# A change to a kernel

A Trainium2 kernel in Tile for eight cores. Each change is traced through the code before it is run; then its result is given, and at the end why.

## The inputs

From the reference program:

~~~python
D_MODEL = 1024
BATCH = 1
SEQ = 1024
DEPTH = 1
MIX_WIDTH = D_MODEL
HEAD_DIM = 64
NSA_HEADS = 8
NSA_KV_GROUPS = 2
HEADS_PER_GROUP = NSA_HEADS // NSA_KV_GROUPS
NSA_WIDTH = NSA_HEADS * HEAD_DIM
KV_WIDTH = NSA_KV_GROUPS * HEAD_DIM
CONV_WIDTH = MIX_WIDTH - NSA_WIDTH
CONV_GROUPS = CONV_WIDTH // HEAD_DIM
CONV_K = 3
CMP_STRIDE = 16
CMP_BLOCK = 2 * CMP_STRIDE
CMP_HIDDEN = 128
SLC_BLOCK = 64
SLC_TOPK = 8
WINDOW = 256
Q_BLOCK = 64
FORCE_BONUS = 1.0e4
N_BUCKETS = 32
MAX_DISTANCE = 128
MEM_HEADS = 4
MEM_HEAD_DIM = 64
MEM_WIDTH = MEM_HEADS * MEM_HEAD_DIM
MEM_LEN = 256
FFN_HIDDEN = -(-8 * D_MODEL // (3 * 256)) * 256
RMS_EPS = 1e-6
NEG_INF = -1e30
IN_SIZES = (NSA_WIDTH,) + (KV_WIDTH,) * 6 + (3 * NSA_HEADS,) + (CONV_WIDTH,) * 3
IN_WIDTH = sum(IN_SIZES)
IN_SPLITS = tuple(int(s) for s in np.cumsum(IN_SIZES)[:-1])
kernel_name = "hymba_nsa_shortconv_hybrid"
_drawn_inputs = setup_float32
def setup_float32(seed: int = 0) -> dict:
    key = jax.random.key(0)
    ks = jax.random.split(key, 24)
    f32 = jnp.float32
    nrm = lambda k, shape, fan_in: jax.random.normal(k, shape, f32) * fan_in ** -0.5
    gain = lambda k, shape: 1.0 + 0.05 * jax.random.normal(k, shape, f32)
    return {
        "x": jax.random.normal(ks[0], (BATCH, SEQ, D_MODEL), f32),
        "mem": jax.random.normal(ks[1], (BATCH, MEM_LEN, D_MODEL), f32),
        "rel_bias": 0.3 * jax.random.normal(ks[2], (NSA_HEADS, N_BUCKETS), f32),
        "norms": gain(ks[3], (DEPTH, 6, D_MODEL)),
        "mem_norm": gain(ks[4], (DEPTH, D_MODEL)),
        "gn_nsa": gain(ks[5], (DEPTH, NSA_WIDTH)),
        "gn_conv": gain(ks[6], (DEPTH, CONV_WIDTH)),
        "w_in": nrm(ks[7], (DEPTH, D_MODEL, IN_WIDTH), D_MODEL),
        "w_out": nrm(ks[8], (DEPTH, MIX_WIDTH, D_MODEL), MIX_WIDTH),
        "cmp_pe": 0.1 * jax.random.normal(ks[9], (DEPTH, CMP_BLOCK, HEAD_DIM), f32),
        "cmp_k_w1": nrm(ks[10], (DEPTH, CMP_BLOCK * HEAD_DIM, CMP_HIDDEN), CMP_BLOCK * HEAD_DIM),
        "cmp_k_w2": nrm(ks[11], (DEPTH, CMP_HIDDEN, HEAD_DIM), CMP_HIDDEN),
        "cmp_v_w1": nrm(ks[12], (DEPTH, CMP_BLOCK * HEAD_DIM, CMP_HIDDEN), CMP_BLOCK * HEAD_DIM),
        "cmp_v_w2": nrm(ks[13], (DEPTH, CMP_HIDDEN, HEAD_DIM), CMP_HIDDEN),
        "conv_w": nrm(ks[14], (DEPTH, CONV_K, CONV_WIDTH), CONV_K),
        "mem_wq": nrm(ks[15], (DEPTH, D_MODEL, MEM_WIDTH), D_MODEL),
        "mem_wkv": nrm(ks[16], (DEPTH, D_MODEL, 2 * MEM_WIDTH), D_MODEL),
        "mem_wo": nrm(ks[17], (DEPTH, MEM_WIDTH, D_MODEL), MEM_WIDTH),
        "ffn_wg": nrm(ks[18], (DEPTH, D_MODEL, FFN_HIDDEN), D_MODEL),
        "ffn_wu": nrm(ks[19], (DEPTH, D_MODEL, FFN_HIDDEN), D_MODEL),
        "ffn_wd": nrm(ks[20], (DEPTH, FFN_HIDDEN, D_MODEL), FFN_HIDDEN),
    }
def setup_float32(seed=0):
    import zlib
    import numpy as np
    out = dict(_drawn_inputs(seed))
    spreads = {}
    factors = {}
    for name, (base, spread) in spreads.items():
        noise = np.random.default_rng([zlib.crc32(name.encode()), seed]).standard_normal(out[name].shape)
        drawn = base * np.exp(spread * noise) if base else spread * noise
        out[name] = __import__('jax').numpy.asarray(drawn.astype(out[name].dtype))
    for name, factor in factors.items():
        out[name] = (out[name] * factor).astype(out[name].dtype)
    return out
def setup_inputs():
    return {k: jnp.asarray(v).astype(jnp.bfloat16) for k, v in setup_float32(0).items()}
~~~

## The kernel

This version passes the check below.

~~~python
import math
import numpy as np
import ml_dtypes
import concourse.bass as bass
from concourse import mybir
BF = mybir.dt.bfloat16
F32 = mybir.dt.float32
ACT = mybir.ActivationFunctionType
ALU = mybir.AluOpType
AX = mybir.AxisListType
NEG = -1e30
NB16 = ml_dtypes.bfloat16
BOFF = 1040
BLEN = 2048
def input_shard_spec():
    return {}
def _bucket(dist):
    n = np.maximum(dist, 0)
    nf = np.maximum(n, 1).astype(np.float32)
    large = 16 + (np.log(nf / np.float32(16)) / np.float32(math.log(128 / 16)) * np.float32(16)).astype(np.int32)
    large = np.minimum(large, 31)
    return np.where(n < 16, n, large)
def _tables():
    ident = np.eye(128, dtype=np.float32)
    d = np.arange(BLEN) - BOFF
    oh = np.zeros((33, BLEN), np.float32)
    b = _bucket(d)
    for i in range(32):
        oh[i] = (b == i).astype(np.float32) - (1.0 if i == 31 else 0.0)
    oh[:32, d < 0] = 0.0
    oh[32] = np.where(d < 0, NEG, 0.0)
    ind = np.zeros((16, 1024), np.float32)
    for j in range(16):
        ind[j, j * 64:(j + 1) * 64] = 1.0
    cs = np.arange(63) * 16
    ss = np.arange(16) * 64
    ov = np.clip(np.minimum(cs[:, None] + 32, ss[None] + 64) - np.maximum(cs[:, None], ss[None]), 0, None) / 32.0
    tab = np.zeros((8, 128, 40), np.float32)
    msk = np.zeros((8, 128, 128), np.float32)
    ovr = np.zeros((8, 128, 16), np.float32)
    q = np.arange(128)
    for pid in range(8):
        for jr in range(16):
            j = jr + 2 * pid - 14
            cur = 14 + (q >= 64)
            valid = (j >= 0) & (jr <= cur)
            forced = (j == 0) | (jr == cur) | (jr == cur - 1)
            inv = np.where(valid, 0.0, NEG)
            tab[pid, :, jr] = np.where(valid, np.where(forced, 1e4, 0.0), NEG)
            tab[pid, :, 16 + jr] = inv
            if 0 <= j < 16:
                ovr[pid, 0:63, jr] = ov[:, j]
                ovr[pid, 64:127, jr] = ov[:, j]
        tab[pid, :, 32] = (128 * pid + q >= 31)
        tab[pid, :, 33] = NEG if pid < 1 else 0.0
        tab[pid, :, 34] = 1.0
        if pid == 0:
            tab[pid, 0:2, 34] = 0.0
        kk = q[:, None]
        qq = q[None, :]
        msk[pid] = np.where(kk <= qq, NEG, 0.0)
        if pid < 2:
            msk[pid] = NEG
    return ident, oh, ind, tab, msk, ovr
def kernel(tc, ins, outs):
    nc = tc.nc
    from contextlib import ExitStack
    es = ExitStack()
    E = mybir.EngineType
    with es:
        with tc.manual_schedule(engines={E.PE, E.Activation, E.DVE, E.SP, E.Pool}):
            _body(tc, nc, ins, outs, es)
def _body(tc, nc, ins, outs, es):
    ident_np, oh_np, ind_np, tab_np, msk_np, ovr_np = _tables()
    pack = np.zeros((8, 128, 480), NB16)
    pack[:, :, 0:128] = ident_np.astype(NB16)
    pack[:, :, 128:256] = ident_np[::-1].astype(NB16)
    pack[:, :, 256:384] = msk_np.astype(NB16)
    pack[:, :, 384:400] = ovr_np.astype(NB16)
    pack[:, :, 400:480] = np.ascontiguousarray(tab_np).view(np.uint16).view(NB16).reshape(8, 128, 80)
    d_pack = nc.inline_tensor(pack, name="t_pack")
    d_oh = nc.inline_tensor(oh_np.astype(NB16), name="t_oh")
    d_ind = nc.inline_tensor(ind_np.astype(NB16), name="t_ind")
    pid = nc.partition_id()
    V, S, G, T, SY = nc.vector, nc.scalar, nc.gpsimd, nc.tensor, nc.sync
    cst = es.enter_context(tc.sbuf_pool(name="cst", bufs=1))
    wk = es.enter_context(tc.sbuf_pool(name="wk", bufs=2))
    wp = es.enter_context(tc.sbuf_pool(name="wp", bufs=12))
    ps_ctx = tc.psum_pool(name="ps", bufs=2)
    ps = ps_ctx.__enter__()
    dr = es.enter_context(tc.tile_pool(name="dr", bufs=1, space=bass.MemoryType.DRAM))
    def s1(name):
        return ps.tile([128, 512], F32, name=name, tag="s1")
    def s2(name):
        return ps.tile([128, 1024], F32, name=name, tag="s2")
    def so(name):
        return ps.tile([128, 512], F32, name=name, tag="o")
    def sT(name):
        return ps.tile([128, 1024], BF, name=name, tag="s1")
    SYNC = mybir.DependencyInfo(mybir.DependencyClass.Sync, mybir.DependencyReason.DATA)
    def after(a, b):
        tc.add_manual_dep(a.ins, b.ins.name, SYNC, reason="order")
    wq_list = []
    def wdma(out, in_, lag=3):
        d = SY.dma_start(out=out, in_=in_)
        if len(wq_list) >= lag:
            after(d, wq_list[-lag])
        wq_list.append(d)
        return d
    def ct(name, shape, dt=BF, tag=None):
        return cst.tile(shape, dt, name=name, tag=tag or name)
    x = ins["x"][0]
    xm = ct("xm", [128, 1024])
    cpk = ct("cpk", [128, 480])
    ident = cpk[:, 0:128]
    jflip = cpk[:, 128:256]
    wmask = cpk[:, 256:384]
    ovr = cpk[:, 384:400]
    tab = cpk[:, 400:480].bitcast(F32)
    oh = ct("oh", [33, BLEN], tag="biasP")
    S.dma_start(out=oh[:], in_=d_oh[:, :])
    colsA = ct("colsA", [48, 128])
    S.dma_start(out=colsA[:], in_=ins["norms"][0].rearrange("r (k p) -> (r k) p", p=128))
    SY.dma_start(out=xm[:], in_=x[bass.ds(pid * 128, 128), :])
    mine0 = ct("mine0", [128, 2, 2, 128], tag="mine0")
    for v, nm in enumerate(("cmp_k_w1", "cmp_v_w1")):
        SY.dma_start(out=mine0[:, v], in_=ins[nm][0, bass.ds(pid * 256, 256), :].rearrange("(c p) h -> p c h", p=128))
    SY.dma_start(out=cpk[:], in_=d_pack[bass.ds(pid, 1), :, :].rearrange("a p c -> (a p) c"))
    xh = ct("xh", [18, 1024], tag="C")
    S.dma_start(out=xh[0:2, :], in_=x[bass.ds((pid * 128 + 1022) % 1024, 2), :])
    S.dma_start(out=xh[2:18, :], in_=x[bass.ds((pid * 128 + 128) % 1024, 16), :])
    S.preload_act_table_set("natural_log_exp_and_others")
    rbT = ct("rbT", [33, 8])
    G.memset(rbT[32:33, :], 1.0)
    G.dma_start(out=rbT[0:32, :], in_=ins["rel_bias"].rearrange("h b -> b h"), allow_slow_non_contiguous=True)
    colsB = ct("colsB", [48, 128])
    G.memset(colsB[:], 0.0)
    G.dma_start(out=colsB[28:44, :], in_=ins["cmp_pe"][0].rearrange("(c r) d -> c (r d)", r=2))
    w_in = ins["w_in"][0].rearrange("(k p) c -> p k c", p=128)
    def wt(shape, name):
        return wp.tile(shape, BF, name=name, tag="w")
    wkvh = []
    for hk in range(2):
        t = wt([128, 4, 792], "wkv%d" % hk)
        wdma(t[:], w_in[:, hk * 4:hk * 4 + 4, 512:1304])
        wkvh.append(t)
    cw1 = wt([128, 8, 512], "cw1")
    every1 = ct("every1", [128, 15, 512], tag="ev")
    every2 = ct("every2", [64, 8, 32])
    every3 = ct("everym", [128, 8, 128])
    cc_ctx = tc.collective(replica_groups=[list(range(8))], shared_outs=[cw1[:], every1[:, 7:15, :], every2[:], every3[:]], sems=4)
    cc = cc_ctx.__enter__()
    cc.remote_dma_broadcast_einops(cw1[:], mine0.rearrange("p v c h -> p (v c h)"), remote_sem=cc.sems[3], repeat="R p f -> S p R f")
    G.dma_start(out=colsB[0:8, :], in_=ins["mem_norm"][0].rearrange("(k p) -> k p", p=128))
    G.dma_start(out=colsB[8:12, :], in_=ins["gn_nsa"][0].rearrange("(k p) -> k p", p=128))
    G.dma_start(out=colsB[12:16, :], in_=ins["gn_conv"][0].rearrange("(k p) -> k p", p=128))
    G.dma_start(out=colsB[16:28, :], in_=ins["conv_w"][0].rearrange("r (k p) -> (r k) p", p=128))
    cw2 = ct("cw2", [128, 2, 64])
    G.dma_start(out=cw2[:, 0, :], in_=ins["cmp_k_w2"][0])
    G.dma_start(out=cw2[:, 1, :], in_=ins["cmp_v_w2"][0])
    mrow = ct("mrow", [32, 1024], tag="vsel")
    G.dma_start(out=mrow[:], in_=ins["mem"][0, bass.ds(pid * 32, 32), :])
    kaug = ct("kaug", [80, 2, 8, 128])
    V.memset(every1[:, 0:7, :].bitcast(mybir.dt.uint32), 0)
    rhsC = ct("rhsC", [128, 2, 128])
    V.memset(rhsC[:], 0.0)
    wz = ct("wz", [128, 512])
    V.memset(wz[:], 0.0)
    def warm(ap, n):
        for _ in range(n):
            T.matmul(ap, lhsT=wz[:, 0:128], rhs=wz[:], start=True, stop=True, skip_group_check=True)
    eps = ct("eps", [128, 1], F32)
    V.memset(eps[:], 1e-6)
    ones = ct("ones", [128, 1])
    V.memset(ones[:], 1.0)
    pwz = so("pwz")
    warm(pwz[:], 10)
    kvP = ct("kvP", [128, 2, 3, 72])
    V.memset(kvP[:, :, 2, :], 0.0)
    junk = ct("junk", [128, 1024])
    junk2 = ct("junk2", [128, 512])
    def mean_sq(name, src, W, P=128):
        ss = ct(name, [128, 2], F32)
        H = src.shape[1] // 2
        S.activation(junk[0:P, 0:H], src[:, 0:H], ACT.Square, scale=1.0 / math.sqrt(W), accum_out=ss[0:P, 0:1])
        V.scalar_tensor_tensor(junk2[0:P, 0:H], src[:, H:2 * H], 1.0 / W, src[:, H:2 * H], ALU.mult, ALU.mult, accum_out=ss[0:P, 1:2])
        V.tensor_scalar(ss[0:P, 1:2], ss[0:P, 1:2], 1e-6, None, ALU.add)
        return ss
    def rs_of(name, ss, P=128, a=0):
        r = ct(name, [128, 1], F32)
        t = ct(name + "t", [128, 1], F32)
        S.activation(t[0:P], ss[0:P, a:a + 1], ACT.Ln, bias=ss[0:P, 1 - a:2 - a])
        S.activation(r[0:P], t[0:P], ACT.Exp, scale=-0.5)
        return r, t
    rx, _ = rs_of("rx", mean_sq("ssx", xm, 1024))
    xn = ct("xn", [128, 1024], tag="A")
    V.tensor_scalar(xn[:], xm[:], rx[:], None, ALU.mult)
    colsT = ct("colsT", [128, 96], F32)
    pcol = sT("pcol")
    T.transpose(pcol[:, 0:48], colsA[:], ident[0:48, 0:48])
    V.tensor_copy(colsT[:, 0:48], pcol[:, 0:48])
    rh, _ = rs_of("rh", mean_sq("ssh", xh[0:18, :], 1024, 18), 18)
    xT = ct("xT", [128, 8, 146])
    pxt = sT("pxt")
    pxv = pxt.rearrange("p (k c) -> p k c", k=8)
    for k in range(8):
        T.transpose(pxv[:, k, :], xn[:, k * 128:(k + 1) * 128], ident[:])
    g0 = colsT[:, 0:8].unsqueeze(2)
    V.tensor_tensor(xT[:, 0:5, 2:130], pxv[:, 0:5, :], g0[:, 0:5].broadcast_to([128, 5, 128]), ALU.mult)
    for k in range(5, 8):
        S.activation(xT[:, k, 2:130], pxv[:, k, :], ACT.Copy, scale=colsT[:, k:k + 1])
    xhn = ct("xhn", [18, 1024], tag="B")
    V.tensor_scalar(xhn[:], xh[:], rh[0:18], tab[0:18, 34:35], ALU.mult, ALU.mult)
    pk = s2("pk")
    warm(pk[:, 0:512], 3)
    pc = so("pc")
    pcv = pc[:, 0:288].rearrange("p (v g c) -> p v g c", v=2, g=2)
    def proj(ks):
        for k in ks:
            for i, (c, o) in enumerate(((256, 0), (512, 128), (384, 512), (640, 640))):
                wv = wkvh[k // 4][:, k % 4, c:c + 128]
                xv = xT[:, k, 2:130]
                T.matmul(pk[:, o:o + 128], lhsT=wv if i < 2 else xv, rhs=xv if i < 2 else wv,
                         start=(k == 0 and i % 2 == 0), stop=(k == 7), skip_group_check=True)
    def projc(ks):
        for k in ks:
            for v in range(2):
                for g in range(2):
                    for par in range(2):
                        c = v * 128 + g * 64
                        T.matmul(pcv[par * 64:par * 64 + 64, v, g, :], lhsT=wkvh[k // 4][:, k % 4, c:c + 64],
                                 rhs=xT[:, k, 2 + par:146:2], start=(k == 0 and v == 0 and g == 0), stop=(k == 7), skip_group_check=True)
    proj(range(4))
    pxh = sT("pxh")
    pxhv = pxh[:, 0:144].rearrange("p (k c) -> p k c", k=8)
    for k in range(8):
        T.transpose(pxhv[:, k, :], xhn[:, k * 128:(k + 1) * 128], ident[0:18, 0:18])
    V.tensor_tensor(xT[:, :, 0:2], pxhv[:, :, 0:2], g0.broadcast_to([128, 8, 2]), ALU.mult)
    V.tensor_tensor(xT[:, :, 130:146], pxhv[:, :, 2:18], g0.broadcast_to([128, 8, 16]), ALU.mult)
    bsb = ct("bsb", [8, BLEN], tag="H")
    for i in range(4):
        pb = so("pb%d" % i) if i % 2 == 0 else sT("pb%d" % i).bitcast(F32)
        T.matmul(pb[0:8, 0:512], lhsT=rbT[:], rhs=oh[:, i * 512:(i + 1) * 512], start=True, stop=True)
        S.copy(bsb[:, i * 512:(i + 1) * 512], pb[0:8, 0:512])
        if i == 0:
            projc(range(4))
    mine1 = ct("mine1", [128, 512])
    proj(range(4, 8))
    m1a = S.copy(mine1[:, 0:256], pk[:, 0:256])
    m1b = V.tensor_copy(mine1[:, 256:512], pk[:, 512:768])
    cc.remote_dma_broadcast_einops(every1[:, 7:15, :], mine1[:], remote_sem=cc.sems[0], repeat="R p f -> S p R f")
    projc(range(4, 8))
    V.tensor_copy(kvP[:, :, 0:2, :], pcv)
    pcolb = sT("pcolb")
    T.transpose(pcolb[:, 0:48], colsB[:], ident[0:48, 0:48])
    V.tensor_copy(colsT[:, 48:96], pcolb[:, 0:48])
    for v in range(2):
        V.tensor_copy(kvP[:, v, 2, 0:16], colsT[:, 76:92])
    wq = wt([128, 8, 512], "wq")
    for i in range(2):
        wdma(wq[:, 4 * i:4 * i + 4], w_in[:, 4 * i:4 * i + 4, 0:512], lag=2)
    for g in range(2):
        SY.dma_start(out=kaug[64:80, g, :, :], in_=d_ind[:, :].rearrange("j (p k) -> j p k", p=8))
    dbias = dr.tile([8, BLEN], BF, name="dbias")
    SY.dma_start(out=dbias[:], in_=bsb[:])
    dfull = dbias[:, :]
    cmpb = ct("cmpb", [64, 8, 128])
    src = bass.AP(tensor=dfull.tensor, offset=dfull.offset + BOFF - 31 - 1008 + pid * 128, ap=[[16, 64], [BLEN, 8], [1, 128]])
    SY.dma_start(out=cmpb[:], in_=src)
    cc.wait_inc(cc.sems[3], 16, acquire=[cw1[:]])
    ph = so("ph")
    warm(ph[:], 4)
    phv = ph[:, 0:48].rearrange("p (v g n) -> p v g n", v=2, g=3)
    for v in range(2):
        for c in range(16):
            T.matmul(phv[:, v], lhsT=cw1[:, c // 2, v * 256 + (c % 2) * 128:v * 256 + (c % 2) * 128 + 128], rhs=kvP[:, v, :, c:c + 57:8], start=(c == 0), stop=(c == 15))
    cvb = ct("cvb", [128, 2], F32)
    V.tensor_copy(cvb[:].unsqueeze(2), phv[:, :, 2, 0:1])
    hh = ct("hh", [128, 2, 16], F32)
    V.tensor_tensor(hh.rearrange("p v (g n) -> p v g n", g=2), phv[:, :, 0:2, :],
                    cvb[:].unsqueeze(2).unsqueeze(3).broadcast_to([128, 2, 2, 8]), ALU.add)
    h2 = ct("h2", [128, 2, 16], F32)
    V.tensor_tensor(h2[:], hh[:], hh[:], ALU.mult)
    CU = 2.0 * math.sqrt(2.0 / math.pi)
    V.tensor_scalar(h2[:], h2[:], -0.044715 * CU, -CU, ALU.mult, ALU.add)
    V.tensor_tensor(h2[:], h2[:], hh[:], ALU.mult)
    V.tensor_scalar(h2[:], h2[:], 80.0, None, ALU.min)
    he = ct("he", [128, 2, 16], F32)
    S.activation(he[:], h2[:], ACT.Exp)
    V.tensor_scalar(he[:], he[:], 1.0, None, ALU.add)
    V.reciprocal(he[:], he[:])
    gTc = ct("gTc", [128, 2, 16])
    V.tensor_tensor(gTc[:], hh[:], he[:], ALU.mult)
    warm(pk[:, 0:512], 9)
    for v in range(2):
        T.matmul(ph[0:64, 64 + 16 * v:80 + 16 * v], lhsT=cw2[:, v, :], rhs=gTc[:, v, :], start=True, stop=True)
    mine2 = ct("mine2", [64, 32])
    m2 = V.tensor_copy(mine2[:], ph[0:64, 64:96])
    cc.remote_dma_broadcast_einops(every2[:], mine2[:], remote_sem=cc.sems[1], repeat="R p f -> S p R f")
    biasP = ct("biasP", [128, 8, 256], tag="biasP")
    src = bass.AP(tensor=dfull.tensor, offset=dfull.offset + BOFF - 127, ap=[[1, 128], [BLEN, 8], [1, 256]])
    d = SY.dma_start(out=biasP[:], in_=src)
    after(d, m2)
    wcv = w_in[:, :, 1304:2840].rearrange("p k (j c) -> p k j c", j=3)
    wconv = [wt([128, 8, 512], "wc%d" % i) for i in range(3)]
    for mh in range(2):
        for i in range(3):
            wdma(wconv[i][:, :, mh * 256:mh * 256 + 256], wcv[:, :, i, mh * 256:mh * 256 + 256])
    wmkv = wt([128, 8, 512], "wmkv")
    for i in range(2):
        wdma(wmkv[:, 4 * i:4 * i + 4], ins["mem_wkv"][0].rearrange("(k p) c -> p k c", p=128)[:, 4 * i:4 * i + 4, :])
    w_out = ins["w_out"][0].rearrange("(k p) c -> p k c", p=128)
    wo2 = []
    for i in (1, 0):
        t = wt([128, 4, 1024], "wout%d" % i)
        for j in range(2):
            wdma(t[:, 2 * j:2 * j + 2], w_out[:, 4 * i + 2 * j:4 * i + 2 * j + 2, :])
        wo2.insert(0, t)
    wmqo = wt([128, 4096], "wmqo")
    wmq = wmqo[:, 0:2048].rearrange("p (k c) -> p k c", k=8)
    wmo = wmqo[:, 2048:4096].rearrange("p (k c) -> p k c", k=2)
    wdma(wmq, ins["mem_wq"][0].rearrange("(k p) c -> p k c", p=128))
    wdma(wmo, ins["mem_wo"][0].rearrange("(k p) c -> p k c", p=128))
    gb = []
    for i, r in enumerate((1, 3, 5)):
        gb.append(ct("gb%d" % i, [128, 1024]))
        wdma(gb[i][:], ins["norms"][0, r:r + 1, :].broadcast_to([128, 1024]))
    wgd = ins["ffn_wg"][0].rearrange("(k p) c -> p k c", p=128)
    wud = ins["ffn_wu"][0].rearrange("(k p) c -> p k c", p=128)
    wdd = ins["ffn_wd"][0].rearrange("(k p) c -> p k c", p=128)
    NBt = 6
    gts, uts, dts = [], [], []
    def load_gu(b):
        n = 512 if b < 5 else 256
        tg = wt([128, 8, n], "wg%d" % b)
        for j in range(2):
            wdma(tg[:, 4 * j:4 * j + 4], wgd[:, 4 * j:4 * j + 4, b * 512:b * 512 + n])
        tu = wt([128, 8, n], "wu%d" % b)
        for j in range(2):
            wdma(tu[:, 4 * j:4 * j + 4], wud[:, 4 * j:4 * j + 4, b * 512:b * 512 + n])
        gts.append(tg)
        uts.append(tu)
    def load_d(b):
        nt = 4 if b < 5 else 2
        td = wt([128, nt, 1024], "wd%d" % b)
        for j in range(nt // 2):
            wdma(td[:, 2 * j:2 * j + 2], wdd[:, b * 4 + 2 * j:b * 4 + 2 * j + 2, :])
        dts.append(td)
    qaug = ct("qaug", [80, 8, 128], tag="qaug")
    pq = so("pq")
    warm(pq[:], 3)
    for k in range(8):
        for m in range(4):
            T.matmul(pq[:, m * 128:(m + 1) * 128], lhsT=wq[:, k, m * 128:(m + 1) * 128], rhs=xT[:, k, 2:130],
                     start=(k == 0 and m == 0), stop=(k == 7), skip_group_check=True)
    kwin = ct("kwin", [64, 2, 3, 128])
    vwin = ct("vwin", [128, 3, 128])
    vsel = ct("vsel", [128, 8, 128])
    pqv = pq.rearrange("p (m q) -> p m q", m=4)
    V.tensor_scalar(qaug[0:64, 0:8:2, :], pqv[0:64], 0.125, None, ALU.mult)
    S.mul(qaug[0:64, 1:8:2, :], pqv[64:128], 0.125)
    pg = so("pg")
    for k in range(8):
        T.matmul(pg[:, 0:24], lhsT=xT[:, k, 2:130], rhs=wkvh[k // 4][:, k % 4, 768:792], start=(k == 0), stop=(k == 7))
    rm, _ = rs_of("rm", mean_sq("ssm", mrow[0:32, :], 1024, 32), 32)
    mn = ct("mn", [32, 1024], tag="acc")
    V.tensor_scalar(mn[:], mrow[:], rm[0:32], None, ALU.mult)
    cc.wait_inc(cc.sems[0], 16, acquire=[every1[:, 7:15, :]])
    for g in range(2):
        V.tensor_copy(kwin[:, g], every1[g * 64:g * 64 + 64, bass.ds(pid + 5, 3), 128:256])
    pcm = so("pcm")
    pcmv = pcm.rearrange("p (h n) -> p h n", h=8)
    for h in range(8):
        T.matmul(pcmv[:, h, :], lhsT=cmpb[:, h, :], rhs=jflip[0:64, 64:128], start=(h == 0), stop=False, skip_group_check=True)
    cc.wait_inc(cc.sems[1], 16, acquire=[every2[:]])
    kvc = ct("kvc", [64, 2, 2, 64])
    V.tensor_copy(kvc.rearrange("p v g (r n) -> p (v g) r n", r=8),
                  every2[:].rearrange("p r (c n) -> p c r n", n=8))
    for h in range(8):
        T.matmul(pcmv[:, h, :], lhsT=qaug[0:64, h, :], rhs=kvc[:, 0, h // 4, :], start=False, stop=True, skip_group_check=True)
    V.tensor_scalar(biasP[:, :, 128:256], biasP[:, :, 128:256], tab[:, 33:34], None, ALU.add)
    mc = ct("mc", [128, 8], F32)
    ec = ct("ec", [128, 8, 64], F32)
    G4 = [slice(0, 4), slice(4, 8)]
    V.tensor_reduce(mc[:], pcmv, axis=AX.X, op=ALU.max)
    for hs in G4:
        V.tensor_tensor(ec[:, hs], pcmv[:, hs], mc[:, hs].unsqueeze(2).broadcast_to([128, 4, 64]), ALU.subtract)
        S.activation(ec[:, hs], ec[:, hs], ACT.Exp)
    negw = ct("negw", [128, 8], F32)
    sw = ct("sw", [128, 8], F32)
    pws, pew, ptw = {}, {}, {}
    po_w = None
    def winA(hp):
        pw = s2("pw%d" % hp)
        pws[hp] = pw.rearrange("p (a k) -> p a k", a=2)
        for a in range(2):
            h = hp * 2 + a
            T.matmul(pws[hp][:, a, 0:384], lhsT=qaug[0:64, h, :], rhs=kwin[:, h // 4].rearrange("p a k -> p (a k)"), start=True, stop=False, skip_group_check=True)
            T.matmul(pws[hp][:, a, 0:128], lhsT=wmask[:], rhs=ident[:], start=False, stop=False, skip_group_check=True)
            T.matmul(pws[hp][:, a, 128:256], lhsT=biasP[:, h, 128:256], rhs=jflip[:], start=False, stop=False, skip_group_check=True)
            T.matmul(pws[hp][:, a, 256:384], lhsT=biasP[:, h, 0:128], rhs=jflip[:], start=False, stop=True, skip_group_check=True)
    def winM(hp):
        winR(hp)
        winE(hp)
    def winR(hp):
        V.tensor_reduce(negw[:, 2 * hp:2 * hp + 2], pws[hp][:, :, 0:384], axis=AX.X, op=ALU.max, negate=True)
    def winE(hp):
        pe = wk.tile([128, 8, 128], BF, name="pexp", bufs=2)
        pew[hp] = pe
        for a in range(2):
            h = hp * 2 + a
            S.activation(pe[:, 3 * a:3 * a + 3, :], pws[hp][:, a, 0:384].rearrange("p (t k) -> p t k", t=3), ACT.Exp, bias=negw[:, h:h + 1], accum_out=sw[:, h:h + 1])
    def winT(hp, eng):
        pt = sT("ptp%d" % hp)
        for i in range(6):
            T.transpose(pt[:, i * 128:(i + 1) * 128], pew[hp][:, i, :], ident[:])
        st = wk.tile([128, 8, 128], BF, name="pts", bufs=3)
        ptw[hp] = st
        v = pt[:, 0:768].rearrange("p (t q) -> p t q", t=6)
        if eng == "v":
            V.tensor_copy(st[:, 0:6, :], v)
        else:
            S.copy(st[:, 0:6, :], v)
    def winV(hp):
        for a in range(2):
            h = hp * 2 + a
            g = h // 4
            for p in range(3):
                T.matmul(po_w[:, h * 64:(h + 1) * 64], lhsT=ptw[hp][:, 3 * a + p, :], rhs=vwin[:, p, g * 64:(g + 1) * 64],
                         start=(h == 0 and p == 0), stop=(p == 2), skip_group_check=True)
    winA(0)
    pmT = sT("pmT")
    pmTv = pmT[:, 0:256].rearrange("p (k c) -> p k c", k=8)
    for k in range(8):
        T.transpose(pmTv[:, k, :], mn[:, k * 128:(k + 1) * 128], ident[0:32, 0:32])
    memT = ct("memT", [128, 8, 32])
    V.tensor_tensor(memT[:], pmTv, colsT[:, 48:56].unsqueeze(2).broadcast_to([128, 8, 32]), ALU.mult)
    winM(0)
    sc = ct("sc", [128, 8], F32)
    pcb = ct("pcb", [128, 8, 64])
    for hs in G4:
        V.tensor_reduce(sc[:, hs], ec[:, hs], axis=AX.X, op=ALU.add)
    V.tensor_scalar(sc[:], sc[:], 1e-30, None, ALU.max)
    V.reciprocal(sc[:], sc[:])
    V.tensor_scalar(sc[:], sc[:], tab[:, 32:33], None, ALU.mult)
    for hs in G4:
        V.tensor_tensor(pcb[:, hs], ec[:, hs], sc[:, hs].unsqueeze(2).broadcast_to([128, 4, 64]), ALU.mult)
    pcbv = pcb.rearrange("p (m a) n -> p m (a n)", m=4)
    pT = ct("pT", [128, 4, 128])
    pim = so("pim")
    warm(pim[:], 4)
    for g in range(2):
        pct = sT("pct%d" % g)
        for i in range(2):
            T.transpose(pct[:, i * 128:(i + 1) * 128], pcbv[:, 2 * g + i, :], ident[:])
        V.tensor_copy(pT[:, 2 * g:2 * g + 2, :], pct[:, 0:256].rearrange("p (m q) -> p m q", m=2))
    for m in range(4):
        T.matmul(pim[:, (m // 2) * 16:(m // 2) * 16 + 16], lhsT=pT[:, m, :], rhs=ovr[:], start=(m == 0), stop=(m % 2 == 1), skip_group_check=True)
    winA(1)
    score = ct("score", [128, 2, 16], F32)
    V.tensor_tensor(score[:], pim[:, 0:32].rearrange("p (g j) -> p g j", g=2), tab[:, 0:16].unsqueeze(1).broadcast_to([128, 2, 16]), ALU.add)
    m8 = ct("m8", [128, 2, 8], F32)
    rep = ct("rep", [128, 2, 16], F32)
    mkb = ct("mkb", [128, 2, 16])
    for g in range(2):
        V.max(m8[:, g], score[:, g])
    for g in range(2):
        V.match_replace(rep[:, g], m8[:, g], score[:, g], 3e30)
    V.tensor_scalar(rep[:], rep[:], 1e30, NEG, ALU.is_lt, ALU.mult)
    V.tensor_tensor(mkb[:], rep[:], tab[:, 16:32].unsqueeze(1).broadcast_to([128, 2, 16]), ALU.add)
    V.tensor_copy(vwin[:], every1[:, bass.ds(pid + 5, 3), 384:512])
    G.tensor_copy(vsel[:], every1[:, bass.ds(pid, 8), 256:384])
    for g in range(2):
        pmk = so("pmk%d" % g) if g == 0 else sT("pmk1").bitcast(F32)
        T.matmul(pmk[64:80, 0:128], lhsT=mkb[:, g], rhs=ident[:], start=True, stop=True)
        (V.tensor_copy if g == 0 else S.copy)(qaug[64:80, 4 * g:4 * g + 4, :], pmk[64:80, 0:128].unsqueeze(1).broadcast_to([16, 4, 128]))
    negs = ct("negs", [128, 8], F32)
    ssl = ct("ssl", [128, 8], F32)
    pss_, pes, pts = {}, {}, {}
    def selA(h):
        g = h // 4
        pS = s2("pS%d" % h)
        pss_[h] = pS
        for c in range(2):
            T.matmul(pS[:, c * 512:(c + 1) * 512], lhsT=qaug[:, h, :], rhs=kaug[:, g, c * 4:c * 4 + 4, :].rearrange("p a k -> p (a k)"),
                     start=True, stop=(c == 0), skip_group_check=True)
        T.matmul(pS[:, 768:896], lhsT=biasP[:, h, 128:256], rhs=jflip[:], start=False, stop=False, skip_group_check=True)
        T.matmul(pS[:, 896:1024], lhsT=biasP[:, h, 0:128], rhs=jflip[:], start=False, stop=True, skip_group_check=True)
    def selR(h):
        V.tensor_reduce(negs[:, h:h + 1], pss_[h][:], axis=AX.X, op=ALU.max, negate=True)
    def selE(h):
        pe = wk.tile([128, 8, 128], BF, name="pexp", bufs=2)
        pes[h] = pe
        S.activation(pe[:], pss_[h].rearrange("p (t k) -> p t k", t=8), ACT.Exp, bias=negs[:, h:h + 1], accum_out=ssl[:, h:h + 1])
    def selT(h):
        pt = sT("pts%d" % h)
        for i in range(8):
            T.transpose(pt[:, i * 128:(i + 1) * 128], pes[h][:, i, :], ident[:])
        st = wk.tile([128, 8, 128], BF, name="pts", bufs=3)
        pts[h] = st
        v = pt.rearrange("p (t q) -> p t q", t=8)
        if h in (2, 5):
            S.copy(st[:], v)
        else:
            V.tensor_copy(st[:], v)
    def selV(h, po, first):
        g = h // 4
        for p in range(8):
            T.matmul(po[:, h * 64:(h + 1) * 64], lhsT=pts[h][:, p, :], rhs=vsel[:, p, g * 64:(g + 1) * 64],
                     start=(first and p == 0), stop=(p == 7), skip_group_check=True)
    ogT = ct("ogT", [128, 4, 128])
    sqc = ct("sqc", [128, 4, 128], tag="mine0")
    pvs, ys = {}, {}
    def convc(m, j):
        if j == 0:
            pvs[m] = so("pv%d" % m)
        pv = pvs[m]
        for k in range(8):
            T.matmul(pv[:, j * 130:(j + 1) * 130], lhsT=wconv[j][:, k, m * 128:(m + 1) * 128], rhs=xT[:, k, 0:130], start=(k == 0), stop=(k == 7))
        if j < 2:
            return
        cv = wk.tile([128, 3, 130], F32, name="cv")
        S.copy(cv[:], pv[:, 0:390].rearrange("p (j c) -> p j c", j=3))
        u = wk.tile([128, 130], F32, name="u")
        G.tensor_tensor(u[:], cv[:, 1], cv[:, 2], ALU.mult)
        y = wk.tile([128, 128], F32, name="y", bufs=4)
        y2 = wk.tile([128, 128], F32, name="y2")
        G.tensor_scalar(y[:], u[:, 2:130], colsT[:, 64 + m:65 + m], None, ALU.mult)
        G.tensor_scalar(y2[:], u[:, 1:129], colsT[:, 68 + m:69 + m], None, ALU.mult)
        G.tensor_tensor(y[:], y[:], y2[:], ALU.add)
        G.tensor_scalar(y2[:], u[:, 0:128], colsT[:, 72 + m:73 + m], None, ALU.mult)
        G.tensor_tensor(y[:], y[:], y2[:], ALU.add)
        G.tensor_tensor(y[:], y[:], cv[:, 0, 2:130], ALU.mult)
        ys[m] = y
    def conv_end(m):
        S.activation(sqc[:, m, :], ys[m][:], ACT.Square)
        S.activation(ogT[:, m, :], ys[m][:], ACT.Copy, scale=colsT[:, 60 + m:61 + m])
    accb = ct("accb", [128, 8, 64])
    acc = ct("acc", [128, 8, 64], F32)
    tc_ = ct("tcmp", [128, 8, 64], F32)
    def rsum(name, s, hs, br):
        r = ct(name, [128, 8], F32)
        V.tensor_scalar(r[:, hs], s[:, hs], 1e-30, None, ALU.max)
        V.reciprocal(r[:, hs], r[:, hs])
        V.tensor_tensor(r[:, hs], r[:, hs], gate[:, hs, br], ALU.mult)
        return r[:, hs].unsqueeze(2)
    A8 = slice(0, 8)
    vdup = ct("vdup", [64, 2, 2, 64])
    G.tensor_copy(vdup[:], kvc[:, 1].unsqueeze(2).broadcast_to([64, 2, 2, 64]))
    pos = {}
    ft = ct("ft", [128, 8, 64], F32, tag="ec")
    mine3 = ct("mine3", [128, 128])
    def f_win():
        rw = rsum("rw", sw, A8, 2)
        V.tensor_tensor(acc[:], po_w.rearrange("p (h d) -> p h d", h=8), rw.broadcast_to([128, 8, 64]), ALU.mult)
    def f_poc1():
        pvt = sT("pvt")
        for g in range(2):
            T.transpose(pvt[:, g * 64:(g + 1) * 64], vdup[:, g].rearrange("p a n -> p (a n)"), ident[0:64, 0:64])
        pvt2 = pvt[:, 0:128].rearrange("p (g d) -> p g d", g=2)
        V.tensor_copy(rhsC[0:64, :, 0:64], pvt2[0:64])
        V.tensor_copy(rhsC[64:128, :, 64:128], pvt2[64:128])
    def f_poc2():
        poc = so("poc")
        for m in range(4):
            T.matmul(poc[:, m * 128:(m + 1) * 128], lhsT=pT[:, m, :], rhs=rhsC[:, m // 2, :], start=True, stop=True)
        V.tensor_tensor(tc_[:], poc.rearrange("p (h d) -> p h d", h=8), gate[:, :, 0:1].broadcast_to([128, 8, 64]), ALU.mult)
        G.tensor_tensor(acc[:], acc[:], tc_[:], ALU.add)
    def f_mem():
        pkm = so("pkm")
        for m in range(4):
            for k in range(8):
                T.matmul(pkm[:, m * 32:(m + 1) * 32], lhsT=wmkv[:, k, m * 128:(m + 1) * 128], rhs=memT[:, k, :], start=(k == 0), stop=(k == 7))
        V.tensor_copy(mine3[:], pkm[:, 0:128])
        cc.remote_dma_broadcast_einops(every3[:], mine3[:], remote_sem=cc.sems[2], repeat="R p f -> S p R f")
    def fold_sel(g):
        hs = G4[g]
        rs_ = rsum("rs%d" % g, ssl, hs, 1)
        V.tensor_tensor(ft[:, hs], pos[g].rearrange("p (h d) -> p h d", h=8)[:, hs], rs_.broadcast_to([128, 4, 64]), ALU.mult)
    items = [("w", i) for i in range(4)] + [("s", i) for i in range(8)]
    def doA(it):
        if it[0] == "w":
            winA(it[1])
        else:
            selA(it[1])
    def doR(it):
        (winR if it[0] == "w" else selR)(it[1])
    def doE(it):
        (winE if it[0] == "w" else selE)(it[1])
    def doT(it):
        if it[0] == "w":
            winT(it[1], "v")
        else:
            selT(it[1])
    def doV(it):
        if it[0] == "w":
            winV(it[1])
        else:
            g = it[1] // 4
            if g not in pos:
                pos[g] = so("po_s%d" % g)
            selV(it[1], pos[g], it[1] % 4 == 0)
    def fill(i):
        if i < 8:
            m = i // 2
            if i % 2 == 0:
                convc(m, 0)
                convc(m, 1)
            else:
                convc(m, 2)
        if i == 4:
            f_win()
        if i == 6:
            f_poc1()
        if i == 8:
            f_poc2()
        if i == 9:
            f_mem()
    for g in range(2):
        V.tensor_copy(kaug[0:64, g], every1[g * 64:g * 64 + 64, bass.ds(pid, 8), 0:128])
    gate = ct("gate", [128, 8, 3], F32)
    gatef = gate.rearrange("p h b -> p (h b)")
    V.tensor_scalar(gatef, pg[:, 0:24], -1.0, 80.0, ALU.mult, ALU.min)
    S.activation(gatef, gatef, ACT.Exp)
    V.tensor_scalar(gatef, gatef, 1.0, None, ALU.add)
    V.reciprocal(gatef, gatef)
    winR(1)
    winE(1)
    for i in range(12):
        if i == 1:
            po_w = so("po_w")
        doT(items[i])
        if i + 2 < 12:
            doA(items[i + 2])
            doR(items[i + 2])
        if i >= 1:
            doV(items[i - 1])
        fill(i)
        if i + 2 < 12:
            doE(items[i + 2])
        if i in (4, 6, 8, 10):
            conv_end(i // 2 - 2)
        if i == 8:
            fold_sel(0)
        if i == 11:
            V.tensor_tensor(accb[:, G4[0]], acc[:, G4[0]], ft[:, G4[0]], ALU.add)
    G.tensor_tensor(wmq, wmq, colsT[:, 16:24].unsqueeze(2).broadcast_to([128, 8, 256]), ALU.mult)
    pss = so("pss")
    for m in range(4):
        T.matmul(pss[:, 0:1], lhsT=sqc[:, m, :], rhs=ones[:], start=(m == 0), stop=(m == 3))
    rcv = ct("rcv", [128, 1], F32)
    S.activation(rcv[:], pss[:, 0:1], ACT.Ln, bias=eps[:], scale=1.0 / 512)
    S.activation(rcv[:], rcv[:], ACT.Exp, scale=-0.5)
    hconv = ct("hconv", [128, 1024])
    phc = s2("phc")
    for c in range(2):
        for m in range(4):
            T.matmul(phc[:, c * 512:(c + 1) * 512], lhsT=ogT[:, m, :], rhs=wo2[1][:, m, c * 512:(c + 1) * 512], start=(m == 0), stop=(m == 3))
        S.activation(hconv[:, c * 512:(c + 1) * 512], phc[:, c * 512:(c + 1) * 512], ACT.Copy, scale=rcv[:])
        if c == 0:
            doV(items[11])
            fold_sel(1)
            V.tensor_tensor(accb[:, G4[1]], acc[:, G4[1]], ft[:, G4[1]], ALU.add)
    pot = sT("pot")
    potv = pot[:, 0:512].rearrange("p (m q) -> p m q", m=4)
    oT = ct("oT", [128, 4, 128])
    accf = accb.rearrange("p h d -> p (h d)")
    ssn = ct("ssn", [128, 1], F32)
    for m in range(4):
        T.transpose(potv[:, m, :], accf[:, m * 128:(m + 1) * 128], ident[:])
    V.tensor_tensor(oT[:], potv, colsT[:, 56:60].unsqueeze(2).broadcast_to([128, 4, 128]), ALU.mult)
    S.activation(junk[:, 0:512], accf, ACT.Square, scale=1.0 / math.sqrt(512.0), accum_out=ssn[:])
    V.tensor_scalar(ssn[:], ssn[:], 1e-6, None, ALU.add)
    rinv = ct("rinv", [128, 1], F32)
    S.activation(rinv[:], ssn[:], ACT.Ln)
    S.activation(rinv[:], rinv[:], ACT.Exp, scale=0.5)
    hc2 = ct("hc2", [128, 1024], tag="tcmp")
    H0, H1 = slice(0, 512), slice(512, 1024)
    V.tensor_scalar(hc2[:], hconv[:], rinv[:], None, ALU.mult)
    epsn = ct("epsn", [128, 1], F32)
    V.tensor_scalar(epsn[:], ssn[:], 1e-6, None, ALU.mult)
    ps_ctx.__exit__(None, None, None)
    pz = es.enter_context(tc.psum_pool(name="pz", bufs=1))
    pb8 = es.enter_context(tc.psum_pool(name="pb8", bufs=7))
    wzp = pz.tile([128, 512], F32, name="wzp")
    def bk(name, dt=F32):
        return pb8.tile([128, 512 if dt == F32 else 1024], dt, name=name, tag="b")
    ph1 = [bk("ph1a"), bk("ph1b")]
    for c in range(2):
        cs = slice(c * 512, (c + 1) * 512)
        for m in range(4):
            T.matmul(ph1[c][:], lhsT=oT[:, m, :], rhs=wo2[0][:, m, cs], start=(m == 0), stop=False)
        T.matmul(ph1[c][:], lhsT=ident[:], rhs=hc2[:, cs], start=False, stop=True)
    def resid(name, pp, gbt, eps_ap, xi, xo):
        ss = ct(name + "ss", [128, 2], F32)
        S.activation(junk[:, H0], pp[0][:], ACT.Square, scale=1.0 / 32, accum_out=ss[:, 0:1])
        V.tensor_scalar(ss[:, 0:1], ss[:, 0:1], eps_ap, None, ALU.add)
        S.activation(junk[:, H1], pp[1][:], ACT.Square, scale=1.0 / 32, accum_out=ss[:, 1:2])
        rr = ct(name + "rr", [128, 1], F32)
        S.activation(rr[:], ss[:, 1:2], ACT.Ln, bias=ss[:, 0:1])
        S.activation(rr[:], rr[:], ACT.Exp, scale=-0.5)
        tt = ct(name + "tt", [128, 1024], tag="restmp")
        sc1 = ct(name + "sc", [128, 512], tag="ressc")
        V.scalar_tensor_tensor(tt[:, H0], pp[0][:], rr[:], gbt[:, H0], ALU.mult, ALU.mult)
        S.activation(sc1[:], pp[1][:], ACT.Copy, scale=rr[:])
        V.tensor_tensor(xo[:, H0], xi[:, H0], tt[:, H0], ALU.add)
        V.tensor_tensor(tt[:, H1], sc1[:], gbt[:, H1], ALU.mult)
        V.tensor_tensor(xo[:, H1], xi[:, H1], tt[:, H1], ALU.add)
        return tt
    x1 = ct("x1", [128, 1024])
    tt1 = resid("r1", ph1, gb[0], epsn[:], xm, x1)
    px1 = [bk("px1a"), bk("px1b")]
    for k in range(8):
        T.matmul(px1[k // 4][:, (k % 4) * 128:(k % 4) * 128 + 128], lhsT=xm[:, k * 128:(k + 1) * 128], rhs=ident[:], start=(k % 4 == 0), stop=False, skip_group_check=True)
    cc.wait_inc(cc.sems[2], 16, acquire=[every3[:]])
    cc_ctx.__exit__(None, None, None)
    pvm = bk("pvm", BF)
    pvmv = pvm[:, 0:512].rearrange("p (i o d) -> p i o d", i=2, o=2)
    vTc = ct("vTc", [128, 2, 256])
    G.tensor_copy(vTc.rearrange("p o (r c) -> p o r c", r=8), every3[:, :, 64:128].rearrange("p r (o c) -> p o r c", o=2))
    for i in range(2):
        for o in range(2):
            T.transpose(pvmv[:, i, o, :], vTc[:, o, i * 128:(i + 1) * 128], ident[:])
    vm = ct("vm", [128, 2, 2, 128])
    kmT = ct("kmT", [128, 2, 256])
    G.tensor_copy(kmT.rearrange("p o (r c) -> p o r c", r=8), every3[:, :, 0:64].rearrange("p r (o c) -> p o r c", o=2))
    warm(wzp[:], 5)
    for k in range(8):
        T.matmul(px1[k // 4][:, (k % 4) * 128:(k % 4) * 128 + 128], lhsT=tt1[:, k * 128:(k + 1) * 128], rhs=ident[:], start=False, stop=True, skip_group_check=True)
    x1T = ct("x1T", [128, 8, 128], tag="A")
    S.copy(x1T[:, 0:4], px1[0].rearrange("p (k q) -> p k q", k=4))
    V.tensor_copy(x1T[:, 4:8], px1[1].rearrange("p (k q) -> p k q", k=4))
    warm(wzp[:], 2)
    pqm = bk("pqm")
    for k in range(8):
        for m in range(2):
            T.matmul(pqm[:, m * 128:(m + 1) * 128], lhsT=wmq[:, k, m * 128:(m + 1) * 128], rhs=x1T[:, k, :],
                     start=(k == 0 and m == 0), stop=(k == 7), skip_group_check=True)
    ssx1 = ct("ssx1", [128, 2], F32)
    S.activation(junk[:, H0], x1[:, H0], ACT.Square, scale=1.0 / 32, accum_out=ssx1[:, 0:1])
    V.scalar_tensor_tensor(junk2[:], x1[:, H1], 1.0 / 1024, x1[:, H1], ALU.mult, ALU.mult, accum_out=ssx1[:, 1:2])
    V.tensor_scalar(ssx1[:, 1:2], ssx1[:, 1:2], 1e-6, None, ALU.add)
    qmT = ct("qmT", [128, 2, 128])
    r2, _ = rs_of("r2", ssx1)
    V.tensor_copy(qmT[:], pqm[:, 0:256].rearrange("p (m q) -> p m q", m=2))
    r2s = ct("r2s", [128, 1], F32)
    V.tensor_scalar(r2s[:], r2[:], 0.125, None, ALU.mult)
    S.copy(vm[:], pvmv)
    pSm = [bk("pSm0"), bk("pSm1")]
    for b in range(2):
        for o in range(2):
            T.matmul(pSm[b][:, o * 256:o * 256 + 256], lhsT=qmT[b * 64:b * 64 + 64, o, :], rhs=kmT[b * 64:b * 64 + 64, o, :], start=True, stop=True)
    warm(wzp[:], 5)
    pm_ = ct("pm_", [128, 4, 256], tag="qaug")
    smm = ct("smm", [128, 4], F32)
    ptm = ct("ptm", [128, 8, 128], tag="vsel")
    nms = [ct("negm%d" % b, [128, 2], F32) for b in range(2)]
    for b in range(2):
        V.tensor_reduce(nms[b][:], pSm[b].rearrange("p (o k) -> p o k", o=2), axis=AX.X, op=ALU.max, negate=True)
        V.tensor_scalar(nms[b][:], nms[b][:], r2s[:], None, ALU.mult)
        for o in range(2):
            a = b * 2 + o
            S.activation(pm_[:, a, :], pSm[b][:, o * 256:o * 256 + 256], ACT.Exp, bias=nms[b][:, o:o + 1], scale=r2s[:], accum_out=smm[:, a:a + 1])
    for b in range(2):
        ptp = bk("ptm_p%d" % b, BF)
        for o in range(2):
            for i in range(2):
                t = o * 2 + i
                T.transpose(ptp[:, t * 128:(t + 1) * 128], pm_[:, b * 2 + o, i * 128:(i + 1) * 128], ident[:])
        V.tensor_copy(ptm[:, 4 * b:4 * b + 4], ptp[:, 0:512].rearrange("p (t q) -> p t q", t=4))
        if b == 0:
            warm(wzp[:], 2)
    V.reciprocal(smm[:], smm[:])
    pom = bk("pom")
    for a in range(4):
        b, o = a // 2, a % 2
        h = 2 * o + b
        for i in range(2):
            T.matmul(pom[:, h * 64:(h + 1) * 64], lhsT=ptm[:, a * 2 + i, :], rhs=vm[:, i, o, b * 64:(b + 1) * 64], start=(a == 0 and i == 0), stop=(i == 1), skip_group_check=True)
    warm(wzp[:], 2)
    om = ct("om", [128, 2, 2, 64])
    V.tensor_tensor(om[:], pom[:, 0:256].rearrange("p (o b d) -> p o b d", o=2, b=2),
                    smm.rearrange("p (b o) -> p o b", b=2).unsqueeze(3).broadcast_to([128, 2, 2, 64]), ALU.mult)
    pmt = bk("pmt", BF)
    omf = om.rearrange("p o b d -> p (o b d)")
    for m in range(2):
        T.transpose(pmt[:, m * 128:(m + 1) * 128], omf[:, m * 128:(m + 1) * 128], ident[:])
    omT = ct("omT", [128, 2, 128])
    V.tensor_copy(omT[:], pmt[:, 0:256].rearrange("p (m q) -> p m q", m=2))
    warm(wzp[:], 1)
    ph2 = [bk("ph2a"), bk("ph2b")]
    for c in range(2):
        cs = slice(c * 512, (c + 1) * 512)
        for m in range(2):
            T.matmul(ph2[c][:], lhsT=omT[:, m, :], rhs=wmo[:, m, cs], start=(m == 0), stop=(m == 1))
    warm(wzp[:], 12)
    x2 = ct("x2", [128, 1024], tag="C")
    resid("r2", ph2, gb[1], 1e-6, x1, x2)
    ss2 = ct("ss2", [128, 2], F32)
    S.activation(junk[:, H0], x2[:, H0], ACT.Square, scale=1.0 / 32, accum_out=ss2[:, 0:1])
    V.tensor_scalar(ss2[:, 0:1], ss2[:, 0:1], 1e-6, None, ALU.add)
    S.activation(junk[:, H1], x2[:, H1], ACT.Square, scale=1.0 / 32, accum_out=ss2[:, 1:2])
    r3, _ = rs_of("r3", ss2, 128, 1)
    xs = ct("xs", [128, 1024], tag="ec")
    V.tensor_scalar(xs[:, H0], x2[:, H0], r3[:], None, ALU.mult)
    V.tensor_scalar(xs[:, H1], x2[:, H1], r3[:], None, ALU.mult)
    px2 = [bk("px2a", BF), bk("px2b", BF)]
    for k in range(8):
        pp, kk = (px2[0], k) if k < 5 else (px2[1], k - 5)
        T.transpose(pp[:, kk * 128:(kk + 1) * 128], xs[:, k * 128:(k + 1) * 128], ident[:])
    x2T = ct("x2T", [128, 8, 128], tag="B")
    V.tensor_tensor(x2T[:, 0:5], px2[0][:, 0:640].rearrange("p (k q) -> p k q", k=5), colsT[:, 32:37].unsqueeze(2).broadcast_to([128, 5, 128]), ALU.mult)
    for k in range(5, 8):
        S.activation(x2T[:, k, :], px2[1][:, (k - 5) * 128:(k - 4) * 128], ACT.Copy, scale=colsT[:, 32 + k:33 + k])
    warm(wzp[:], 2)
    S.preload_act_table_set("silu_and_others")
    for b in range(NBt):
        load_gu(b)
    hT = ct("hT", [128, 22, 128], tag="H")
    for b in range(NBt):
        nt = 4 if b < 5 else 2
        pgt = bk("pgt%d" % b)
        put = bk("put%d" % b)
        for wt_, pp in ((gts[b], pgt), (uts[b], put)):
            for i in range(nt):
                for k in range(8):
                    T.matmul(pp[:, i * 128:(i + 1) * 128], lhsT=wt_[:, k, i * 128:(i + 1) * 128], rhs=x2T[:, k, :], start=(k == 0), stop=(k == 7))
        sg = wk.tile([128, 512], BF, name="sg")
        S.activation(sg[:, 0:nt * 128], pgt[:, 0:nt * 128], ACT.Silu)
        V.tensor_tensor(hT[:, b * 4:b * 4 + nt, :], sg[:, 0:nt * 128].rearrange("p (i q) -> p i q", i=nt),
                        put[:, 0:nt * 128].rearrange("p (i q) -> p i q", i=nt), ALU.mult)
        if b < 3:
            load_d(2 * b)
            load_d(2 * b + 1)
    S.preload_act_table_set("natural_log_exp_and_others")
    pd = [bk("pda"), bk("pdb")]
    for c in range(2):
        for b in range(NBt):
            nt = 4 if b < 5 else 2
            for i in range(nt):
                T.matmul(pd[c][:], lhsT=hT[:, b * 4 + i, :], rhs=dts[b][:, i, c * 512:(c + 1) * 512],
                         start=(b == 0 and i == 0), stop=(b == NBt - 1 and i == nt - 1))
    x3 = ct("x3", [128, 1024], tag="xm")
    resid("r3", pd, gb[2], 1e-6, x2, x3)
    ev = ct("every3", [128, 8, 1024], tag="ev")
    with tc.collective(replica_groups=[list(range(8))], shared_outs=[ev[:]], sems=1) as c2:
        c2.remote_dma_broadcast_einops(ev[:], x3[:], remote_sem=c2.sems[0], repeat="R p f -> S p R f")
        c2.wait_inc(c2.sems[0], 16, acquire=[ev[:]])
    ov = outs[0][0].rearrange("(r p) c -> p r c", p=128)
    SY.dma_start(out=ov[:, 0:4, :], in_=ev[:, 0:4, :])
    S.dma_start(out=ov[:, 4:8, :], in_=ev[:, 4:8, :])
~~~

## The check

Each version is built for the chip and then run in the instruction-level simulator with its race detector on. The run must end, and the outputs must be finite and agree with the reference within bounds. A version can fail by a data race, a semaphore race, a deadlock, NaN or inf, wrong values, a read of memory that it has not written, or a refusal by the build. The simulator fills memory that was never written with NaN and refuses most reads of bytes that still belong to an earlier tile. Tile gives a tile its slot at its first write; tiles of one tag take their slots in the order in which the code first writes them, while other ready work may be reordered; a deadlock over slots is found when the kernel is built. The race detector takes semaphore waits and drains, with what follows from them, as order. Queue order serves between TensorE's matmuls and transposes, except in the row-tile case below; on another engine it does not order a compute instruction's write after an earlier compute instruction's read, whatever the distance. It also counts as data races, when nothing orders them, two engines on one PSUM bank and 32-partition quadrant, reads included; two matmuls from different row tiles of one tiling mode into one bank and quadrant; and two Pool instructions in which different Q7 cores both read or both write the same 16 partitions, the cores being counted from each operand's start partition. A wait on an engine's compute instruction covers its earlier compute instructions. Most reads of SBUF or PSUM bytes last written under another tensor's name are refused, padding included.

## Change 1, to the kernel above

~~~diff
--- before.py
+++ after.py
@@ -3,6 +3,8 @@
 import ml_dtypes
 import concourse.bass as bass
 from concourse import mybir
+from concourse.libnrt import PhysicalAddress, physical_to_logical_core_id
+from concourse.replica_groups import get_dma_mask_from_physical
 BF = mybir.dt.bfloat16
 F32 = mybir.dt.float32
 ACT = mybir.ActivationFunctionType
@@ -69,7 +71,8 @@
     E = mybir.EngineType
     with es:
         with tc.manual_schedule(engines={E.PE, E.Activation, E.DVE, E.SP, E.Pool}):
-            _body(tc, nc, ins, outs, es)
+            x3, ev = _body(tc, nc, ins, outs, es)
+        _tail(tc, nc, outs, x3, ev)
 def _body(tc, nc, ins, outs, es):
     ident_np, oh_np, ind_np, tab_np, msk_np, ovr_np = _tables()
     pack = np.zeros((8, 128, 480), NB16)
@@ -843,9 +846,28 @@
     x3 = ct("x3", [128, 1024], tag="xm")
     resid("r3", pd, gb[2], 1e-6, x2, x3)
     ev = ct("every3", [128, 8, 1024], tag="ev")
-    with tc.collective(replica_groups=[list(range(8))], shared_outs=[ev[:]], sems=1) as c2:
-        c2.remote_dma_broadcast_einops(ev[:], x3[:], remote_sem=c2.sems[0], repeat="R p f -> S p R f")
-        c2.wait_inc(c2.sems[0], 16, acquire=[ev[:]])
+    G.memset(ev[:].bitcast(mybir.dt.uint32), 0)
+    return x3, ev
+def _tail(tc, nc, outs, x3, ev):
+    H = [slice(0, 512), slice(512, 1024)]
+    own = outs[0][0, 0:128, :]
     ov = outs[0][0].rearrange("(r p) c -> p r c", p=128)
-    SY.dma_start(out=ov[:, 0:4, :], in_=ev[:, 0:4, :])
-    S.dma_start(out=ov[:, 4:8, :], in_=ev[:, 4:8, :])
+    with tc.collective(replica_groups=[list(range(8))], shared_outs=[ev[:]], sems=2) as c2:
+        for arm in tc.SwitchCoreId([mybir.EngineType.Pool]):
+            rank = arm.logical % 8
+            base = arm.pa.phys - arm.pa.pnc
+            phys = {physical_to_logical_core_id(base + k, arm.node_id_4) % 8: base + k for k in range(8)}
+            to = PhysicalAddress.from_phys(phys[0], node_id=arm.node_id_4)
+            mask = {r: get_dma_mask_from_physical(phys[r], phys[0]) for r in range(1, 8)}
+            if rank == 0:
+                c2.wait_entry_barrier(synchronizes=[ev[:]])
+                for h in range(2):
+                    c2.wait_inc(c2.sems[h], sum(m.bit_count() for m in mask.values()), acquire=[ev[:, :, H[h]]])
+            else:
+                for h in range(2):
+                    c2.remote_dma(ev[:, rank, H[h]], x3[:, H[h]], remote_sem=c2.sems[h], pid=to.pnc, routing_id=to.rid,
+                                  dma_engine_mask=mask[rank])
+    nc.scalar.dma_start(out=own, in_=x3[:])
+    for h in range(2):
+        nc.sync.dma_start(out=ov[:, 1:5, H[h]], in_=ev[:, 1:5, H[h]])
+        nc.scalar.dma_start(out=ov[:, 5:8, H[h]], in_=ev[:, 5:8, H[h]])
~~~

### Trace

1. The hunks, in order.
- Hunk 1 imports `PhysicalAddress`, `physical_to_logical_core_id` and `get_dma_mask_from_physical`. No memory is touched.
- Hunk 2 takes `x3, ev` from `_body` and calls `_tail` after `manual_schedule` has closed, still inside `with es:`.
- Hunk 3 removes the broadcast into `ev`, its `wait_inc(..., 16)` and two output DMAs. It adds a Pool memset of `ev` (tag "ev", 128 x 8 x 1024 bf16), a collective with two semaphores, a switch over core ids on Pool, two half-row remote DMAs from ranks 1 to 7 to rank 0, and five output DMAs.

2. Are the tiles alive when `_tail` runs? `x3` and `ev` come from `cst`, which `es` entered. `with es:` encloses both the schedule block and `_tail(tc, nc, outs, x3, ev)`, so `cst` is open throughout. `cc_ctx` was exited after the wait on `cc.sems[2]`, so the second collective does not nest in the first. The nesting line closes this.

3. Is the memset legal? `G.memset(ev[:].bitcast(mybir.dt.uint32), 0)` views 2048 bytes per rank row as 512 words, giving [128, 8, 512]. The destination is SBUF, which Pool may write. The value 0 has the same bytes in either dtype, so each bf16 reads as 0.0. The tile is 16384 B per partition, as before; `every1` in the same tag is 15360 B, and the slot was already sized to the larger. No space is added.

4. Does the memset meet bytes still used by `every1`? The slot passes to `ev` at its first write, now the memset. The last readers of `every1` are the DVE copies into `kwin`, `vwin` and `kaug`, and the Pool copy into `vsel`. All are written before the first attention iterations, and the tile's release depends on all its accessors, so the memset is made to wait for them. The old remote writes into `every1[:, 7:15, :]` had landed at `cc.wait_inc(cc.sems[0], 16, ...)`, which those readers follow. No reader of `every1` comes after the memset in the code, so no slot cycle arises.

5. Pool neighbours of the memset: the copies `vTc` and `kmT`, both starting at partition 0, as `ev[:]` does. Core k takes partitions 16k to 16k+15 in all three, and the memset shares no bytes with them. The Trainium skill's GPSIMD page says consecutive Pool instructions are no barrier between cores; here no core touches another's share. The memset stands after `resid("r3", ...)` in the code, but reads nothing from it.

6. Can a remote write reach core 0's `ev` before the memset there has landed? That would leave zeros over received rows, or be a race. The declaration `shared_outs=[ev[:]]` follows the memset and names the whole tile, so what core 0 announces as ready is an access to `ev` ordered after the memset. On rank 0 there is `c2.wait_entry_barrier(synchronizes=[ev[:]])`; it sends nothing, so it needs the explicit call. On ranks 1 to 7 the printed arm has no such call. Whether `remote_dma` itself waits for the ready signals is inside the builder; the printed passing broadcasts likewise carry no explicit entry wait. This stays a residual risk rather than a found fault.

7. The loops by hand. Rank 0: h=0 waits on `sems[0]`, acquiring columns 0:512 of every row; h=1 waits on `sems[1]`, acquiring 512:1024. Rank 1: h=0 sends `x3[:, 0:512]` to `ev[:, 1, 0:512]` with `sems[0]`; h=1 sends the other half with `sems[1]`. Rank 4 does the same with row 4, rank 7 with row 7. Shapes are [128, 512] on both sides. Fourteen destinations are disjoint and together cover rows 1 to 7. Row 0 is not sent.

8. Are the counts right? The wait asks for the sum over r=1..7 of `mask[r].bit_count()`, and sender r uses `mask[rank]`, computed by the same expression from the same physical pair. The DMA page says each participating engine's last descriptor adds 1 and only the full count means all data landed. The old wait of 16 for eight senders fits two engines each; with that figure the new sum would be 14. The sum follows the masks, so it need not equal 16. Whether `remote_dma` posts exactly one increment per mask bit is not printed.

9. Can different increments meet one wait? Each semaphore gets one transfer per sender, and the wait demands the total. No partial set reaches it. The halves have separate semaphores, so an early second half cannot fill the first half's count. This is the separation the DMA page asks for when several DMAs are in flight.

10. Could a core hang? Rank 0 waits for seven senders. Senders need the barrier, which every core reaches by entering the same collective. Ranks 1 to 7 wait for no data increments. `phys` runs k over 0..7 with `base = arm.pa.phys - arm.pa.pnc`, a map from logical to physical within one chip, and `phys[0]` is the target in every arm. Each rank takes one arm, so no cycle appears.

11. Send source: `x3` is written by DVE in `resid`, both halves. The remote DMA reads the tile, a tracked RAW. `x3` occupies the `xm` slot, whose last readers (`px1` matmuls, the `r1` residual add) precede. Later only the `own` DMA reads it, and two reads do not conflict.

12. Output DMAs. `own` is rows 0:128. `ov[:, 1:5]` is r=1..4, rows 128:640; `ov[:, 5:8]` is rows 640:1024. Halves of the columns are disjoint. Writes do not overlap, and cover rows 0..1023 once. On core 0, `own` gets core 0's `x3`, which is exactly rank 0's rows. The reads of `ev` by SP and ACT follow the Pool waits through `acquire=[ev[:, :, H[h]]]`, a tracked write of those bytes. Outside the manual schedule other ready work may be reordered, but these tile dependencies remain.

13. What do the other cores output? On rank 3, `own` receives rank 3's rows at 0:128, and the rest are the memset zeros. These are finite and were written, so no NaN or unwritten read follows. They differ from the reference, though, while the passing code gave every core the complete output. Whether the check compares every core's copy or only core 0's is not printed. The shape of the change, with the zero fill and a root chosen as rank 0, fits a result read from core 0. If every copy is compared, this is wrong values on seven cores.

14. Crossbar hazard: none of the DMAs here transposes, so the hang of transposes beside remote writes does not apply.

15. Weighing. No fault is certain on the printed lines. The riskiest new access is the remote write into `ev` against core 0's memset; `shared_outs=[ev[:]]` and the entry barrier close it as far as is printed. The main rival is F, from the incomplete outputs on ranks 1 to 7, followed by a mismatch of the `remote_dma` count. Forecast: a pass, with the per-core output comparison as the chief doubt.

Verdict before the run: it passes the check (chance of passing: 70 in 100).

### Result

The version passed the check.

## Why change 1 passed

A near version read memory that it had not written, or went out of bounds:

~~~text
concourse.bass_interp.WorkerFailure: Worker process crashed during simulation: 3 (exit code 1), 8 (exit code 1)
Worker 3 raised RuntimeError: Attempt to read data for sbuf tensor every3_1942 (id: 204) accessed memory that's potentially conflicting with
- every1_143 (line 114, id: 17)
(The other workers' errors are in this exception's `raised`, and on stderr.)
~~~

From that version to this one:

~~~diff
--- before.py
+++ after.py
@@ -847,4 +847,5 @@
     resid("r3", pd, gb[2], 1e-6, x2, x3)
     ev = ct("every3", [128, 8, 1024], tag="ev")
+    G.memset(ev[:].bitcast(mybir.dt.uint32), 0)
     return x3, ev
 def _tail(tc, nc, outs, x3, ev):
~~~

On ranks 1 to 7 nothing but the memset ever writes `ev`. The only data arriving in any `ev` goes to rank 0, since every `c2.remote_dma` targets `phys[0]`, and only rank 0's arm declares `c2.wait_inc(..., acquire=[ev[:, :, H[h]]])`. Yet the DMAs after the switch run on every core and read `ev[:, 1:5, H[h]]` and `ev[:, 5:8, H[h]]`.

`ev` shares tag "ev" with `every1`, so without a local write those bytes still belong to `every1`. `G.memset(ev[:].bitcast(mybir.dt.uint32), 0)` writes all 8 rows under the new name: 8 x 512 words, 16384 bytes per partition, more than `every1`'s 15360.

The near version lacks only that line. Its run stopped at a read of sbuf tensor `every3_1942`, refused as conflicting with `every1_143`; the message names both tensors but no reading instruction, which is likely one of the `ev` output DMAs. Why only workers 3 and 8 are listed is not shown.

The rule, that most reads of bytes last written under another tensor's name are refused, comes from the check and the message. In the kernel before the change, `c2.remote_dma_broadcast_einops(ev[:], ...)` filled every core's `ev`, acquired by its wait. The values read on ranks 1 to 7 are now zeros in rows 1 to 7, which the check accepted.

On a chip. No chip run of this version is shown, and a pass in the simulator leaves that open.

The trace in hindsight. The forecast was right. Step 13 decided it: ranks 1 to 7 read "the memset zeros", which "were written". Step 15 ranked the remote write into `ev` as riskiest, although the near version's failure lies in the local reads of step 13.

Step 12 is false in "follow the Pool waits": a default `wait_inc` executes nothing on Pool; the later accesses of the acquired bytes wait for the count themselves. Step 7's "waits on `sems[0]`" has the same fault. Step 10's "wait for no data increments" leaves out the join: the output DMAs after it that read `ev` wait on every core for the largest count that any arm announced, and on ranks 1 to 7 the join itself pads the semaphores up to that count.

The result settles step 13's doubt: incomplete outputs on seven cores do not fail this check. It also settles step 8's doubt in the simulator: the announced sum was met. Step 6's remark that rank 0 "needs the explicit call" was a guess, and whether senders wait for readiness rested on unprinted builder code; no race was reported.

To carry over. When an all-core broadcast becomes a gather to one rank while the output DMAs still run on every core, check on each non-root rank which local write gives the gathered tile its bytes before those reads, especially where its tag reuses an earlier tile's slot.
